# A change to a kernel

A Trainium2 kernel in raw Bass. Each change is traced through the code before it is run; then its result is given, and at the end why.

## The inputs

From the reference program:

~~~python
D_MODEL = 1024
BATCH = 1
SEQ = 128
DEPTH = 2
DEC_BATCH = 1
DEC_SEQ = 512
PAST_LEN = 128
GRID_W = 64
ROPE_BASE = 10000.0
EPS = 1e-6
Q_BLOCK = 128
H_M = 4
DK_M = 64
DV_M = 128
MLSTM_CHUNK = 64
F_BIAS = 3.0
H_A = 8
Q_RANK = 384
KV_RANK = 256
NOPE_A = 64
ROPE_A = 32
V_A = 64
H_D = 4
DK_D = 64
DV_D = 128
D_FF = 4 * D_MODEL
IN_SPLITS = (H_M * DK_M, H_M * DK_M, H_M * DV_M, H_M * DV_M, 4 * H_M,
             Q_RANK, KV_RANK, ROPE_A,
             H_D * 2 * DK_D, H_D * 2 * DK_D, H_D * DV_D,
             3 * D_MODEL)
IN_COLS = (2 * H_M * DK_M + 2 * H_M * DV_M + 4 * H_M + Q_RANK + KV_RANK + ROPE_A
           + 4 * H_D * DK_D + H_D * DV_D + 3 * D_MODEL)
kernel_name = "hybrid_mlstm_mla_diffattn_dit_step"
~~~

The reference program's inputs, by name, type and shape:

~~~text
x_prompt: float32 [1, 128, 1024]
x_sample: float32 [1, 512, 1024]
c: float32 [1, 1024]
cache_mla_ckv: float32 [1, 2, 128, 256]
cache_mla_krope: float32 [1, 2, 128, 32]
cache_diff_k: float32 [1, 2, 128, 4, 128]
cache_diff_v: float32 [1, 2, 128, 4, 128]
state_mlstm_C: float32 [1, 2, 2, 4, 64, 128]
state_mlstm_n: float32 [1, 2, 2, 4, 64]
state_mlstm_m: float32 [1, 2, 2, 4]
c_ctx: float32 [1024]
w_mod: float32 [2, 1024, 6144]
b_mod: float32 [2, 6144]
norm1_g: float32 [2, 1024]
w_in: float32 [2, 1024, 6832]
mlstm_gate_b: float32 [2, 16]
mlstm_norm_g: float32 [2, 512]
mla_q_norm_g: float32 [2, 384]
mla_w_q_up: float32 [2, 384, 768]
mla_kv_norm_g: float32 [2, 256]
mla_w_kv_up: float32 [2, 256, 1024]
diff_lambda: float32 [2, 4, 64]
diff_norm_g: float32 [2, 512]
w_br_mlstm: float32 [2, 512, 1024]
w_br_mla: float32 [2, 512, 1024]
w_br_diff: float32 [2, 512, 1024]
w_out: float32 [2, 1024, 1024]
norm2_g: float32 [2, 1024]
w_ff1: float32 [2, 1024, 4096]
w_ff2: float32 [2, 4096, 1024]
final_norm_g: float32 [1024]
~~~

## The kernel

This version passes the check below. Parts that the changes do not touch are left out, as marked.

~~~python
import math
from contextlib import ExitStack
import numpy as np
import concourse.bass as bass
from concourse import mybir
D = 1024
CTX, LAT, PAST = 128, 512, 128
DEPTH = 2
T = CTX + LAT
TK = T + PAST
HALF = T // 2
P = 128
KD = D // P
H_M, DK_M, DV_M = 4, 64, 128
# ... lines 15 to 22 left out
UNITS = 2 * H_M
ROWS = 32 + H_M
# ... lines 25 to 83 left out
NORMS = {"norm1": 0, "kn": 1, "qn": 2, "dn": 3, "norm2": 7}
N_NORMS = 8
SOURCES = {"norm2": 0, "norm1": 8}
N_SOURCES = 16
PAIR_PRODUCTS = 6 * (2 * KD + 2 * 4)
SLOTS = 2 * (5 * H_D + 1)
def products_before(slot):
    return 4 * PAIR_PRODUCTS * slot // SLOTS
def half_tile(n):
    p, r = divmod(n, PAIR_PRODUCTS)
    if r < 12 * KD:
        return p, r // (3 * KD), r % (3 * KD)
    return p, 4 + (r - 12 * KD) // 12, (r - 12 * KD) % 12
def half_tiles_done(slot):
    done = []
    for n in range(products_before(slot), products_before(slot + 1)):
        p, item, at = half_tile(n)
        if at == (3 * KD if item < 4 else 12) - 1:
            done.append((p, item))
    return done
GATE_USE_D = [0, 1, 2, 3, 8, 9, 12, 13]
BRANCH_USE_D = [4, 5, 6, 7, 10, 11, 14, 15]
GATE_BLOCK_D = [0, 1, 2, 3, 6, 7, 9, 10]
BRANCH_BLOCK_D = [4, 5, 8, 11]
def _columns(parts):
    at, out = 0, {}
    for name, n in parts:
        out[name] = (at, at + n)
        at += n
    return out, at
SMALL, SMALL_W = _columns([("bmod", 48), ("n1", 8), ("n2", 8), ("ng_m", 4), ("ng_q", KQ), ("ng_kv", KKV),
                           ("ng_d", 4), ("gb", 2), ("m0row", 1), ("m0", UNITS), ("lam", 256), ("lam_init", 2),
                           ("fin", 8), ("C0", 4 * DV_1)])
CONST, CONST_W = _columns([("ones", P), ("ident", P), ("eps", 1), ("cos_d", LAT), ("sin_d", LAT), ("cos_a", LAT), ("sin_a", LAT), ("mask_f", P),
                           ("mask_b", P), ("row_sel", UNITS * P), ("key_side", 2)])
EARLY = CONST["eps"][1]
PAST_C, PAST_W = _columns([("ckv", KKV * PAST), ("kr", PAST), ("dk", 4 * PAST), ("dv", H_D * DV_D)])
NEG = -1e30
VALUE_TILES = ((0, 1), (2, 3), (4,), (5,))
def unit(n):
    g, side = divmod(n, 2)
    d, pair = g % 2, g // 2
    h = 2 * pair + side
    return g, d, h, pair, 64 * side
LATE = 4
def key_tiles(d):
    return (0, 1, 2, 3, LATE) if d == 0 else (3, 2, 1, 0, LATE)
def use_tiles(d, i):
    return key_tiles(d)[i:i + 1] if i < 3 else key_tiles(d)[3:5]
def span(d, j):
    if j == LATE:
        return 0, CTX
    return (CTX + P * j, T) if d == 0 else (CTX, CTX + P * (j + 1))
E_AT = [{}, {}]
for _d in range(2):
    _at = 0
    for _j in key_tiles(_d):
        E_AT[_d][_j] = _at
        _at += span(_d, _j)[1] - span(_d, _j)[0]
E_W = _at
def trunk(nc, xT, condT, consts, small_d, past_d, first_d, w_d, yT, o_ckv, o_kr, o_dk, o_dv, o_C, o_m):
    f32, f32r = mybir.dt.float32, mybir.dt.float32r
    ALU, ACT, AX = mybir.AluOpType, mybir.ActivationFunctionType, mybir.AxisListType
    ctx = ExitStack()
    with ctx:
        base = [(nc.sbuf_base + 63) // 64 * 64]
        def at(name, shape, offset, dt=f32):
            return nc.alloc_sbuf_tensor_at(name, shape, dt, offset=offset)
        def sb(name, shape, dt=f32):
            off = base[0]
            base[0] += (int(np.prod(shape[1:])) * 4 + 63) // 64 * 64
            return at(name, shape, off, dt)
        def sem(name):
            return ctx.enter_context(nc.semaphore(name))
        x = sb("x", [P, KD, T])
        act_hi, act_lo = sb("act_hi", [P, KD, T], f32r), sb("act_lo", [P, KD, T], f32r)
        raw = sb("raw", [P, RAW, BLK])
        w_hi, w_lo = sb("w_hi", [P, SPLIT, BLK], f32r), sb("w_lo", [P, SPLIT, BLK], f32r)
# ... lines 162 to 167 stand in the diff
        mods = sb("mods", [P, DEPTH, 48, 2])
        scale1, scale2 = sb("scale1", [P, KD, 2]), sb("scale2", [P, KD, 2])
        cols = sb("cols", [P, 32])
        mod_row = sb("mod_row", [P, 2, 256])
        rs = sb("rs", [P, T])
        sq = sb("sq", [P, 2, T])
        t1, t2 = sb("t1", [P, T]), sq[:, 1, :]
        stage = sb("stage", [P, 2, T])
        crossed = [rs, sq[:, 0, :]]
        A0 = base[0]
        first_mod = at("first_mod", [P, MOD_A, BLK], A0)
        qm, km = at("qm", [P, 2, T], A0), at("km", [P, 2, T], A0 + 5120)
        vm = at("vm", [P, 5, H_M, DV_1], A0 + 10240)
        om_hi, om_lo = at("om_hi", [P, 4, T], A0, f32r), at("om_lo", [P, 4, T], A0 + 10240, f32r)
# ... lines 182 to 188 stand in the diff
        more_bcd = at("more_bcd", [P, 2, T], A0 + 68416)
        bcd = [sq[:, 0, :], sq[:, 1, :], more_bcd[:, 0, :], more_bcd[:, 1, :]]
        rden, ssq = at("rden", [P, 2, 6], A0 + 73536), at("ssq", [P, H_M, 5], A0 + 73600)
        rms = at("rms", [P, H_M, 5], A0 + 73728)
        key_raw = at("key_raw", [P, T], A0 + 61120)
        key_pairs = at("key_pairs", [P, T], A0 + 51200)
        q_a, o_a = at("q_a", [P, H_A, T], A0), at("o_a", [P, 4, T], A0)
        k_a = at("k_a", [P, H_A, TK], A0 + 20480)
        qn_hi, qn_lo = at("qn_hi", [P, KQ, T], A0 + 20480, f32r), at("qn_lo", [P, KQ, T], A0 + 28160, f32r)
        acq = at("acq", [P, KQ, T], A0 + 35840)
        oa_hi, oa_lo = at("oa_hi", [P, 4, T], A0 + 50176, f32r), at("oa_lo", [P, 4, T], A0 + 60416, f32r)
        v_a, ckv = at("v_a", [P, 6, 512], A0 + 45056), at("ckv", [P, KKV, TK], A0 + 45056)
        ckv_hi, ckv_lo = at("ckv_hi", [P, KKV, TK], A0 + 57344, f32r), at("ckv_lo", [P, KKV, TK], A0 + 63488, f32r)
        prob_a = at("prob_a", [P, 2, T], A0 + 57344)
        probT_a = at("probT_a", [P, 4, 5, P], A0 + 62464)
        key_rope = at("key_rope", [P, TK], A0 + 72704)
        q_d, k_d = at("q_d", [P, 4, T], A0), at("k_d", [P, 4, TK], A0 + 10240)
        v_d = at("v_d", [P, 6, 512], A0 + 22528)
        prob_d = at("prob_d", [P, 4, T], A0 + 34816)
        tanh_d = [stage[:, 0, :], stage[:, 1, :], prob_d[:, 0, :], prob_d[:, 1, :]]
        head_sq = [sq[:, 0, :], sq[:, 1, :], rs[:, :], prob_d[:, 0, :]]
        probT_d = at("probT_d", [P, 2, 5, P], A0 + 45056)
        od_hi, od_lo = at("od_hi", [P, 4, T], A0 + 10240, f32r), at("od_lo", [P, 4, T], A0 + 20480, f32r)
        u_hi, u_lo = at("u_hi", [P, KD, T + 2], A0, f32r), at("u_lo", [P, KD, T + 2], A0 + 20544, f32r)
        ff_hi, ff_lo = act_hi, act_lo
        y_hi, y_lo = at("y_hi", [P, 6, T], A0 + 41088, f32r), at("y_lo", [P, 6, T], A0 + 56448, f32r)
        def y_tile(k):
            return (y_hi[:, k, :], y_lo[:, k, :]) if k < 6 else (act_hi[:, k, :], act_lo[:, k, :])
        big = [ctx.enter_context(nc.psum_tensor(f"big{b}", [P, 2, 512], f32)) for b in range(2)]
        four = ctx.enter_context(nc.psum_tensor("four", [P, 4, 512], f32))
        two, last_two = four[:, 0:2, :], four[:, 2:4, :]
        one = [four[:, 2, :], four[:, 3, :]]
        half_banks = [four[:, 3, 0:HALF], four[:, 0, 0:HALF]]
        turned_d = four[:, 1:3, :].rearrange("p a c -> p (a c)")[:, 0:T]
        out_d = [four[:, 2, P:2 * P], four[:, 2, 2 * P:3 * P]]
        def c_(name, rows_=slice(0, P)):
            return cst[rows_, CONST[name][0]:CONST[name][1]]
# ... lines 226 to 232 stand in the diff
        key_side = c_("key_side", pair_rows)
        def slot_of(l, block):
            return (l * DENSE + block) % SPLIT
        def slots(n):
            return (two, last_two)[n % 2][:, :, 0:3 * (DV_M + 1)].rearrange("p b (s e) -> p b s e", e=DV_M + 1)
        def num_slot(n, i):
            return slots(n)[:, i // 3, i % 3, :]
        def tokens(i):
            return slice(0, CTX) if i == LATE else slice(CTX + P * i, CTX + P * i + P)
        g_half, g_diff, neg_lam = cols[:, 0:4], cols[:, 4:8], cols[:, 8:9]
        lam_tmp = cols[:, 9:12]
        shift_hi, shift_lo = sem("shift_hi"), sem("shift_lo")
        shift_out = cols[:, 28:32].rearrange("p (s g) -> p s g", g=2)
        neg_max, row_sum = cols[:, 12:16], cols[:, 16:20]
        raw_loaded = [sem(f"raw_loaded{i}") for i in range(RAW)]
        mod_block_used = sem("mod_block_used")
        split_ready, block_used = sem("split_ready"), sem("block_used")
        ready, free = [sem("ready_a"), sem("ready_b")], [sem("free_a"), sem("free_b")]
        cond_loaded = sem("cond_loaded")
        x_loaded, cst_loaded, small_loaded = sem("x_loaded"), sem("cst_loaded"), sem("small_loaded")
        early_loaded = sem("early_loaded")
        first_mod_loaded = [sem(f"first_mod_loaded{i}") for i in range(MOD_A // 4)]
        started = sem("started")
        cond_done = sem("cond_done")
        fifth_ready = sem("fifth_ready")
        half_ready, half_free = [sem("half_ready_a"), sem("half_ready_b")], [sem("half_free_a"), sem("half_free_b")]
        half_gated, half_merged, half_added = sem("half_gated"), sem("half_merged"), sem("half_added")
        out_copied = sem("out_copied")
        gather_done, small_sum = sem("gather_done"), sem("small_sum")
        row_copied, row_turned = sem("row_copied"), sem("row_turned")
# ... lines 263 to 306 left out
        def prob_tile(i):
            return prob_a[:, i % 3, :] if i % 3 < 2 else t1
# ... lines 309 to 339 left out
        def _(pool):
            def masked(l, n):
                g, d, h, _, _ = unit(n)
                u = H_M * d + h
# ... lines 344 to 349 left out
            def weighted_queries(l, g):
                pool.wait_ge(inter_ready, l * 4 + g + 1)
                nc.gpsimd.tensor_tensor(stage[:, g % 2, 0:LAT], stage[:, g % 2, 0:LAT], qm[:, g // 2, CTX:T],
                                        ALU.mult).then_inc(qw_ready, 1)
            def add_half_branches(l, p):
                for item in range(4):
                    m, h = divmod(item, 2)
                    z = slice(h * HALF, (h + 1) * HALF)
                    pool.wait_ge(half_merged, l * 16 + 4 * p + item + 1)
                    nc.gpsimd.tensor_tensor(y[:, 2 * p + m, z], y[:, 2 * p + m, z], t1[:, z], ALU.add).then_inc(half_added, 1)
                    if h:
                        pool.drain().then_inc(y_done, 1)
            def before_split(l, block):
# ... lines 363 to 365 left out
                if block == FIRST_BLOCK["mo"] + 3:
                    pool.wait_ge(cst_loaded, 16)
                for first, groups in ((FIRST_BLOCK["mo"] + 3, (0,)), (FIRST_BLOCK["acq"], (1,)),
                                      (FIRST_BLOCK["acq"] + 1, (2, 3))):
                    for g in groups if block == first else ():
# ... lines 371 to 374 left out
            for l in range(DEPTH):
                for block in range(DENSE):
# ... lines 377 to 382 left out
                    nc.gpsimd.tensor_tensor(w_hi[:, to, :], raw[:, slot, :],
                                            ones[:, 0:1].to_broadcast([P, BLK]), ALU.mult)
                    pool.drain()
                    nc.gpsimd.tensor_tensor(w_lo[:, to, :], raw[:, slot, :], w_hi[:, to, :].bitcast(f32),
                                            ALU.subtract).then_inc(split_ready, 1)
# ... lines 388 to 392 left out
        def _(pe):
            mm = nc.tensor.matmul
            def block_start(l, b):
                pe.wait_ge(split_ready, l * DENSE + b + 1)
            def project(l, uses, first_block, tiles, nk, hi, lo, n=HALF, arrived=None, more=0, tile=None):
                for p in range(tiles * nk):
# ... lines 399 to 408 left out
                    for h in range(2):
# ... lines 410 to 416 left out
                        first = mm(ps, wh, ah, start=k == 0, stop=False)
                        if q == 0 and h == 0:
                            first.then_inc(block_used, 1)
                        mm(ps, wh, al, start=False, stop=False)
                        last = mm(ps, wl, ah, start=False, stop=k == nk - 1)
                    if k == nk - 1:
                        last.then_inc(ready[uses[m] % 2], 1)
            def project_tokens(l, uses, first_block, arrived=None, behind=None):
# ... lines 425 to 428 left out
                for b in range(4):
# ... lines 430 to 434 left out
                    for t, kk in order:
# ... lines 436 to 440 left out
                        first = mm(outs[t], ah, wh, start=k == 0, stop=False)
                        if t == 0 and kk == 0:
                            first.then_inc(block_used, 1)
                        mm(outs[t], al, wh, start=False, stop=False)
                        last = mm(outs[t], ah, wl, start=False, stop=k == KD - 1)
# ... lines 446 to 451 left out
            def norm_sums(n, first_sq):
                l = n // 2
                pe.wait_ge(gather_done, n + 1)
                for h in range(2):
                    mm(last_two[:, h, 0:HALF], ones, t1[:, h * HALF:(h + 1) * HALF], start=True, stop=False)
                pe.wait_ge(sq_ready, l * SQUARES + first_sq + KD)
                for h in range(2):
                    last = mm(last_two[:, h, 0:HALF], ones, sq[:, (KD - 1) % 2, h * HALF:(h + 1) * HALF],
                              start=False, stop=True)
                last.then_inc(norm_sum, 1)
            def head_sums(l, name, heads):
                for h in heads:
# ... lines 464 to 467 left out
                    for a in range(2):
                        last = mm((two, last_two)[h % 2][:, a, 0:HALF], ones, head_sq[h][:, a * HALF:(a + 1) * HALF],
                                  start=True, stop=True)
                    last.then_inc(head_sum, 1)
            def small_sums(l, t, first_sq, n):
                for k in range(n):
                    pe.wait_ge(sq_ready, l * SQUARES + first_sq + k + 1)
                    for h in range(2):
                        last = mm(t[:, h, 0:HALF], ones, sq[:, k % 2, h * HALF:(h + 1) * HALF],
                                  start=k == 0, stop=k == n - 1)
                    last.then_inc(small_sum if k == n - 1 else sq_used, 1)
            def mod_block(l, n, out):
# ... lines 480 to 487 left out
                for r in range(4):
                    last = mm(out[32 * r:32 * r + 32, :], cond[:, k, :], src[:, 256 * r:256 * r + 256],
                              start=k == 0, stop=k == KD - 1)
                last.then_inc(mod_block_used, 1)
            def mod_turn(l, c, out):
                q = l * MOD_CHUNKS + c
                pe.wait_ge(row_copied, q + 1)
                for j in range(2):
                    last = nc.tensor.transpose(out[:, P * j:P * j + P], mod_row[:, q % 2, P * j:P * j + P], ident)
# ... lines 497 to 557 left out
            def merge_a(l, slot):
                for n in range(products_before(slot), products_before(slot + 1)):
# ... lines 560 to 577 left out
                    one_product = mm(half_banks[h], src, moving, start=at == 0, stop=at == 3 * nk - 1)
# ... lines 579 to 582 left out
            def attend_d(l):
                units = attention_units(H_D, 1)
                n = len(units)
                def scores(i):
# ... lines 587 to 593 left out
                    for c in range((k1 - k0) // w):
                        for m, use in enumerate(uses):
                            ps, b, _ = buf(use)
                            r = slice(64 * m, 64 * m + 64)
                            last = mm(ps[:, c, 0:w], q_d[r, h, q0:q1], k_d[r, h, k0 + c * w:k0 + c * w + w],
# ... lines 599 to 601 left out
                def turn(i):
# ... lines 603 to 605 left out
                    for c in range(1 if t == LATE else 5):
                        if c == 4 and i:
                            pe.wait_ge(out_copied, l * 20 + i)
                        last = nc.tensor.transpose(turned_d[:, P * c:P * c + P], src[:, P * c:P * c + P], ident)
                    last.then_inc(pT_ready, 1)
                def values(i):
# ... lines 612 to 615 left out
                    for c in range(1 if t == LATE else 5):
                        last = mm(out_d[i % 2], v_d[:, c if t == LATE else c + 1, P * h:P * h + P],
# ... lines 618 to 629 left out
            def attend(l, beside):
                units = attention_units(H_A, 2)
                def scores(i):
# ... lines 633 to 641 left out
                    for c in range((k1 - k0) // n):
                        last = mm(ps[:, c, 0:n], q_a[:, h, q0:q1], k_a[:, h, k0 + c * n:k0 + c * n + n],
                                  start=True, stop=True)
                    last.then_inc(ready[b], 1)
                def turn(i):
# ... lines 647 to 651 left out
                    for c in range(1 if t == LATE else 5):
                        out = two[:, 0, P * c:P * c + P] if c < 4 else two[:, 1, 0:P]
                        last = nc.tensor.transpose(out, src[:, P * c:P * c + P], ident)
                    last.then_inc(pT_ready, 1)
                def values(j):
# ... lines 657 to 662 left out
                    for c in range(1 if t == LATE else 5):
                        for g in range(2):
                            turned = probT_a[:, (2 * j + g) % 4, c, :]
                            r, h = slice(64 * g, 64 * g + 64), 2 * p + g
                            if t == LATE:
                                last = mm(one[1][r, 0:CTX], v_a[:, 0, V_A * h:V_A * h + V_A], turned,
                                          start=True, stop=True)
                            else:
                                last = mm(one[0][r, P * t:P * t + P], v_a[:, c + 1, V_A * h:V_A * h + V_A], turned,
# ... lines 672 to 686 left out
            for l in range(DEPTH):
# ... lines 688 to 703 left out
                    project(l, USE[name], FIRST_BLOCK[name], n, KD, act_hi, act_lo)
                def output_gate(m):
                    project(l, USE["mo"][m:], FIRST_BLOCK["mo"] + m, 1, KD, act_hi, act_lo)
                def key_columns():
                    pe.wait_ge(cst_loaded, 16)
                    pe.wait_ge(vm_ready, l + 1)
                    pe.wait_ge(qk_ready, l + 1)
                    for j in range(2):
                        mm(two[:, 0, P * j:P * j + P], km[:, j, 0:CTX], ident, start=True, stop=True)
                    pe.wait_ge(rows_ready, l + 1)
                    for t in range(5):
                        last = mm(two[:, 1, ROWS * t:ROWS * t + ROWS], rows[0][:, P * t:P * t + P],
                                  ident[0:ROWS, 0:ROWS], start=True, stop=True)
                    last.then_inc(colsT_ready, 1)
                def floor_columns():
                    pe.wait_ge(expm_ready, l + 1)
                    pe.wait_ge(colsT_copied, l + 1)
                    for i in range(5):
                        a = ROWS * (5 + i)
                        last = mm(two[:, 1, a:a + ROWS], rows[5][:, tokens(i)], ident[0:ROWS, 0:ROWS],
                                  start=True, stop=True)
                    last.then_inc(ecol_ready, 1)
                def broadcast(i):
                    half, part = divmod(i, 3)
                    use = USE["bc"][i]
                    wait_free(pe, l, use)
                    t, b, _ = buf(use)
                    if part < 2:
                        pieces = [(2 * half + part, 0, CTX, T)]
                    else:
# ... lines 734 to 741 stand in the diff
                    d, pair = g % 2, g // 2
                    use = USE["ms"][4 * g + i]
                    wait_free(pe, l, use)
                    t, b, _ = buf(use)
                    for j in use_tiles(d, i):
                        s0, _ = queries(j)
                        q0, q1 = span(d, j)
                        o = P if j == LATE else 0
                        for side in range(2):
                            r = slice(64 * side, 64 * side + 64)
                            last = mm(t[:, side, o:o + q1 - q0], km[r, pair, s0:s0 + P], qm[r, pair, q0:q1],
                                      start=True, stop=True)
                    last.then_inc(ready[b], 1)
                def m_values(n):
                    g, d, h, pair, par = unit(n)
                    r = slice(par, par + 64)
                    if n == 0:
                        pe.wait_ge(colsT_copied, l + 1)
                        pe.wait_ge(ecol_copied, l + 1)
                    if n >= 2:
                        pe.wait_ge(num_added if d == 0 else num_read, l * H_M + unit(n - 2)[2] + 1)
                    pe.wait_ge(qw_ready, l * 4 + g + 1)
                    A = ea[:, n % 4, :]
                    order = key_tiles(d)[0:4]
                    for i in order:
                        mm(num_slot(n, i), stage[r, g % 2, P * i:P * i + P], C0[r, 2 * d + pair, 0:DV_M + 1],
                           start=i == 3 or i == order[d], stop=False)
                    for at, i in enumerate(order):
                        pe.wait_ge(a_ready, l * 32 + 8 * g + 2 * at + n % 2 + 1)
                        for j in order[0:at + 1]:
                            a = E_AT[d][j] + CTX + P * i - span(d, j)[0]
                            mm(num_slot(n, i), A[:, a:a + P], vm[:, j + 1, h, 0:DV_M + 1], start=False,
                               stop=j == i == 2 - 2 * d)
                    a = E_AT[d][LATE]
                    mm(num_slot(n, LATE), A[:, a:a + CTX], vm[:, 0, h, 0:DV_M + 1], start=False, stop=False)
                    pe.wait_ge(kw_ready, l * UNITS + 2 * g + 2)
                    mm(num_slot(n, 5), kw[:, g, :], vm[:, 0, h, 0:DV_M + 1], start=False, stop=True)\
                        .then_inc(num_ready, 1)
                def turn_head(h):
                    pe.wait_ge(h_ready, l * H_M + h + 1)
# ... lines 782 to 784 left out
                    for i in range(5):
                        last = nc.tensor.transpose(flat[:, tokens(i)], bc_all[:, h, tokens(i)], ident)
# ... lines 787 to 832 left out
                for i, tiles in enumerate(VALUE_TILES):
# ... lines 834 to 836 left out
                    for tt, t in enumerate(tiles):
                        for kk in range(KKV):
                            wh, wl = w_hi[:, slot, 512 * kk:512 * kk + 512], w_lo[:, slot, 512 * kk:512 * kk + 512]
                            ah, al = ckv_hi[:, kk, P * t:P * t + P], ckv_lo[:, kk, P * t:P * t + P]
                            first = mm(ps[:, tt, :], ah, wh, start=kk == 0, stop=False)
                            if t + kk == 0:
                                first.then_inc(block_used, 1)
                            mm(ps[:, tt, :], al, wh, start=False, stop=False)
                            last = mm(ps[:, tt, :], ah, wl, start=False, stop=kk == KKV - 1)
# ... lines 846 to 881 left out
        def _(act):
# ... lines 883 to 892 left out
            def load_logarithm():
                f(cols[:, 27:28], eps, ACT.Ln)
            def inverse_root(n, norm):
                act.wait_ge(rs_used, n // 2 * N_NORMS + norm + 1)
                act.wait_ge(norm_sum, n + 1)
                f(two_parts(rs[:, :]), halves(last_two), ACT.Ln, bias=eps, scale=1.0 / D)
                act.drain()
                f(rs[:, :], rs[:, :], ACT.Exp, scale=-0.5).then_inc(rs_ready, 1)
            def small_root(l, t, norm, n):
                act.wait_ge(rs_used, l * N_NORMS + norm + 1)
                act.wait_ge(small_sum, l * 2 + norm - NORMS["kn"] + 1)
                f(two_parts(rs[:, :]), halves(t), ACT.Ln, bias=eps, scale=1.0 / n)
# ... lines 905 to 909 left out
            def head_roots(l, name, heads):
                for h in heads:
                    act.wait_ge(rs_used, l * N_NORMS + NORMS[name] + 1)
                    act.wait_ge(head_sum, l * 4 + h + 1)
                    f(two_parts(head_sq[h]), halves((two, last_two)[h % 2]), ACT.Ln, bias=eps, scale=1.0 / P)\
# ... lines 915 to 1073 left out
            f(t1[:, 0:32 * KD].rearrange("p (k g) -> p k g", g=32), cond[:, :, :], ACT.Tanh, scale=0.5).then_inc(cond_done, 1)
# ... lines 1075 to 1077 left out
            for l in range(DEPTH):
                if l == 0:
# ... lines 1080 to 1083 left out
                    act.dma_start(cst[:, EARLY:], consts[:, EARLY:]).then_inc(cst_loaded, 16)
# ... lines 1085 to 1098 left out
                f(rows[5][:, :], rows[1][:, :], ACT.Abs)
                act.drain()
                f(rows[5][:, :], rows[5][:, :], ACT.Exp, scale=-1.0)
                act.drain()
                f(rows[5][:, :], rows[5][:, :], ACT.Ln, bias=ones[0:ROWS, 0:1]).then_inc(soft_rows, 1)
# ... lines 1104 to 1119 left out
                def weights_of_state(g):
                    if g >= 2:
                        act.wait_ge(num_ready, l * UNITS + 2 * (g - 2) + 2)
                    else:
                        act.wait_ge(bc_copied, l * 6 + 3)
                    for n in (2 * g, 2 * g + 1):
                        _, d, h, _, par = unit(n)
                        r = slice(par, par + 64)
                        last = f(stage[r, g % 2, 0:LAT], bc_all[r, H_M * d + h, CTX:T], ACT.Exp,
                                 bias=s_("m0", r)[:, H_M * d + h:H_M * d + h + 1])
                    last.then_inc(inter_ready, 1)
                def exps(g, i):
                    d = g % 2
                    for n in (2 * g, 2 * g + 1):
                        _, _, h, _, _ = unit(n)
                        u, row, e = H_M * d + h, 32 * d + h, ea[:, n % 4, :]
                        if i == 0:
                            act.wait_ge(bcd_ready, l * UNITS + n + 1)
                            if g >= 2:
                                act.wait_ge(num_ready, l * UNITS + n - 3)
# ... lines 1140 to 1148 left out
                def keep_values(n):
                    g, d, h, pair, par = unit(n)
                    r = slice(par, par + 64)
                    act.wait_ge(rden_ready, l * UNITS + n + 1)
# ... lines 1153 to 1156 left out
                def head_squares(g):
                    for n in (2 * g, 2 * g + 1):
                        h = unit(n)[2]
                        act.wait_ge(num_added, l * H_M + h + 1)
                        f(bc_all[:, H_M + h, :], bc_all[:, h, :], ACT.Square).then_inc(h_squared, 1)
                act.wait_ge(rows_ready, l + 1)
                f(rows[5][:, :], rows[1][:, :], ACT.Exp, scale=-1.0).then_inc(expm_ready, 1)
                act.dma_start(o_m[l, 0:H_M, :], rows[1][0:H_M, CTX - 1:CTX]).then_inc(state_stored, 16)
                act.dma_start(o_m[l, H_M:UNITS, :], rows[1][32:32 + H_M, 0:1]).then_inc(state_stored, 16)
                output_gate(0)
                act.wait_ge(colsT_ready, l + 1)
                f(acol[:, :, :], two[:, 1, 0:5 * ROWS].rearrange("p (t r) -> p t r", r=ROWS), ACT.Copy)
# ... lines 1169 to 1173 left out
                f(ecol[:, 0:5, :], two[:, 1, 5 * ROWS:10 * ROWS].rearrange("p (t r) -> p t r", r=ROWS), ACT.Copy)\
# ... lines 1175 to 1199 left out
                act.wait_ge(num_added, l * H_M + H_M)
# ... lines 1201 to 1203 left out
                f(rms[:, :, :], ssq[:, :, :], ACT.Ln, bias=eps, scale=1.0 / DV_M)
# ... lines 1205 to 1210 left out
                for h in range(H_M):
# ... lines 1212 to 1282 left out
                for m in range(8):
# ... lines 1284 to 1296 left out
                    for g in range(4):
                        r, o = slice(32 * g, 32 * g + 32), slice(32 * (g ^ 1), 32 * (g ^ 1) + 32)
# ... lines 1299 to 1356 left out
            f(two_parts(rs[:, :]), halves(last_two), ACT.Ln, bias=eps, scale=1.0 / D)
# ... lines 1358 to 1361 left out
        def _(dve):
            v = nc.vector
            def remainder(l, name, k, lo, src, hi, more=0):
                dve.wait_ge(hi_done, l * SPLITS + more + (FIRST_SPLIT[name] + k + 1))
                v.tensor_tensor(lo, src, hi.bitcast(f32), ALU.subtract).then_inc(lo_done, 1)
            def gather(l, first_sq, k):
                if 0 < k < KD - 1:
                    dve.wait_ge(sq_ready, l * SQUARES + first_sq + k + 1)
                    v.tensor_tensor(t1[:, :], sq[:, 0, :] if k == 1 else t1[:, :], sq[:, k % 2, :], ALU.add)\
# ... lines 1371 to 1386 left out
            def merge_d(l, behind):
                dve.wait_ge(half_added, l * 16 + 16)
                for m in range(8):
# ... lines 1390 to 1393 left out
                    v.scalar_tensor_tensor(two_parts(t1[:, :]), two_parts(tanh_d[m % 4]), 1.0, halves(t), ALU.add,
                                           ALU.mult).then_inc(free[b], 1)
                    dve.drain()
                    v.tensor_tensor(y[:, m, :], y[:, m, :], t1[:, :], ALU.add).then_inc(y_done, 1)
# ... lines 1398 to 1400 left out
            def half_branches(l, slot):
                for p, item in half_tiles_done(slot):
# ... lines 1403 to 1405 left out
                    z = slice(h * HALF, (h + 1) * HALF)
# ... lines 1407 to 1410 left out
                    v.scalar_tensor_tensor(t1[:, z], stage[:, m, z], 1.0, half_banks[h], ALU.add, ALU.mult)\
# ... lines 1412 to 1492 left out
            silu = t1[:, 0:32 * KD].rearrange("p (k g) -> p k g", g=32)
# ... lines 1494 to 1498 left out
            def start_lambda(l):
                dve.wait_ge(small_loaded, l * 16 + 16)
                lam = s_("lam").rearrange("p (a d) -> p a d", d=DK_D)
                v.tensor_tensor(t1[:, 0:64], lam[:, 0, :], lam[:, 1, :], ALU.mult)
                v.tensor_tensor(t1[:, 64:128], lam[:, 2, :], lam[:, 3, :], ALU.mult)
                dve.drain()
                v.tensor_reduce(lam_tmp[:, 0:2], t1[:, 0:128].rearrange("p (a d) -> p a d", d=64), AX.X, ALU.add)\
                    .then_inc(lam_sums, 1)
            def finish_lambda(l):
                dve.wait_ge(lam_exps, l + 1)
                v.tensor_tensor(lam_tmp[:, 2:3], lam_tmp[:, 1:2], lam_tmp[:, 0:1], ALU.subtract)
                dve.drain()
                v.tensor_tensor(neg_lam, lam_tmp[:, 2:3], s_("lam_init")[:, 0:1], ALU.subtract)
# ... lines 1512 to 1555 left out
            def shift_and_split(l, norm, split_name, first_shift):
                dve.wait_ge(rs_ready, l * N_NORMS + NORMS[norm] + 1)
                for k in range(KD + 1):
                    if k < KD:
                        v.tensor_tensor(y[:, k, :], y[:, k, :], rs[:, :], ALU.mult).then_inc(whole, 1)
                    if k:
                        dve.wait_ge(hi_done, l * SPLITS + FIRST_SPLIT[split_name] + k)
                        for g, a, b in GROUPS:
                            last = v.scalar_tensor_tensor(act_lo[:, k - 1, a:b], y[:, k - 1, a:b],
                                                          mods[:, l, first_shift + k - 1, g:g + 1],
                                                          act_hi[:, k - 1, a:b].bitcast(f32), ALU.add, ALU.subtract)
                        last.then_inc(lo_done, 1)
                    dve.drain()
                v.memset(cols[:, 31:32], 0.0).then_inc(rs_used, 1)
            for l in range(DEPTH):
                if l == 0:
                    dve.wait_ge(x_loaded, 16)
                    for k in range(KD):
                        gather(0, FIRST_SQ["norm1"], k)
                    normalise_x()
                    dve.wait_ge(small_loaded, 16)
                    keep_mod(0, 0, 1, two[:, 0, 256:512])
                    keep_mod(0, 1, 0, two[:, 1, 256:512])
                if l:
                    shift_and_split(l, "norm1", "h1", 0)
                if l == 0:
                    split_first()
                    start_lambda(0)
                    finish_lambda(0)
                v.memset(vm[:, :, :, DV_M:DV_M + 1], 1.0)
                v.memset(ecol[:, 5, :], 1.0)
                use = USE["mg"][0]
                wait_ready(dve, l, use)
                t, b, _ = buf(use)
                v.tensor_scalar(two_parts(rows[0][:, :]), halves(t)[0:ROWS], s_("gb")[0:ROWS, 0:1], None, ALU.add)
                v.tensor_scalar(two_parts(rows[1][:, :]), halves(t)[64:64 + ROWS], s_("gb")[64:64 + ROWS, 1:2], None,
                                ALU.add)
# ... lines 1593 to 1599 stand in the diff
                v.tensor_scalar(rows[1][:, :], rows[1][:, :], 0.0, None, ALU.min)
                dve.drain()
                v.tensor_tensor(rows[1][:, :], rows[1][:, :], rows[5][:, :], ALU.subtract)
                dve.drain()
                def scans(dst, data0, data1, op0, op1, first):
                    for r, a, b_, back in ((0, 0, CTX, 0), (0, CTX, T, 0), (32, 0, CTX, 1), (32, CTX, T, 1)):
                        def w(tile):
                            ap = tile[r:r + H_M, a:b_]
                            return ap[:, ::-1] if back else ap
                        init = 0.0 if first is None or a == 0 else first[r:r + H_M, 0:1]
                        v.tensor_tensor_scan(w(dst), w(data0), w(data1), init, op0, op1)
                    dve.drain()
                scans(rows[2], rows[3], rows[1], ALU.mult, ALU.add, None)
                v.tensor_tensor(rows[0][:, :], rows[0][:, :], rows[2][:, :], ALU.subtract)
# ... lines 1614 to 1620 stand in the diff
                    use = USE["bc"][i]
                    wait_ready(dve, l, use)
                    t, b, _ = buf(use)
                    both = bc_all[:, :, :].rearrange("p (d h) t -> p d h t", h=H_M)
                    if part < 2:
                        last = v.tensor_copy(both[:, :, 2 * half + part, CTX:T], t[:, :, :])
                    else:
                        last = v.tensor_copy(both[:, :, 2 * half:2 * half + 2, 0:CTX],
                                             t[:, :, 0:2 * CTX].rearrange("p d (h t) -> p d h t", t=CTX))
                    last.then_inc(free[b], 1)
                    dve.drain().then_inc(bc_copied, 1)
                def products(g, i):
                    d = g % 2
                    use = USE["ms"][4 * g + i]
                    t, b, _ = buf(use)
                    a = E_AT[d][use_tiles(d, i)[0]]
                    width = sum(span(d, j)[1] - span(d, j)[0] for j in use_tiles(d, i))
                    wait_ready(dve, l, use)
                    for n in (2 * g, 2 * g + 1):
                        _, _, h, _, par = unit(n)
                        e = ea[:, n % 4, :]
                        dve.wait_ge(e_ready, l * 32 + 8 * g + 2 * i + n % 2 + 1)
                        if i == 3:
                            z = E_AT[d][LATE] + (CTX - 1 if d == 0 else 0)
                            v.tensor_scalar(kw[:, g, par:par + 64], ktok[:, DK_M * h:DK_M * h + DK_M], e[:, z:z + 1],
                                            None, ALU.mult).then_inc(kw_ready, 1)
                            dve.drain()
                        v.tensor_tensor(e[:, a:a + width], e[:, a:a + width], t[:, n % 2, 0:width], ALU.mult)\
                            .then_inc(a_ready, 1)
                    dve.drain().then_inc(free[b], 1)
                def divisors(n):
# ... lines 1652 to 1656 left out
                    dve.wait_ge(num_ready, l * UNITS + n + 1)
                    dve.wait_ge(ecol_copied, l + 1)
                    if d:
                        dve.wait_ge(num_read, l * H_M + h + 1)
# ... lines 1661 to 1666 left out
                    if d:
# ... lines 1668 to 1671 left out
                        rows_ = slice(par, par + 64)
                        v.tensor_copy(c_new[rows_, 2 * d + pair, 0:DV_M + 1], num_slot(n, 5)[rows_, :])
                        dve.drain().then_inc(num_added, 1)
                def head_sums_of(h):
                    dve.wait_ge(h_squared, l * H_M + h + 1)
                    v.tensor_reduce(ssq[:, h, :], bc_all[:, H_M + h, :].rearrange("p (t e) -> p t e", e=DV_M),
# ... lines 1678 to 1697 left out
                for h in range(H_M):
# ... lines 1699 to 1701 left out
                dve.wait_ge(mo_ready, l * H_M + H_M)
                for h in range(H_M + 1):
                    if h < H_M:
                        dve.wait_ge(head_turned, l * H_M + h + 1)
# ... lines 1706 to 1731 left out
                lat = slice(CTX, T)
                dve.wait_ge(key_paired, l * 64 + 64)
                v.tensor_tensor(t1[pair_rows, lat], key_pairs[pair_rows, lat], c_("cos_a", pair_rows), ALU.mult)
                v.tensor_tensor(t2[64:96, lat], key_pairs[96:128, lat], c_("sin_a", slice(96, 128)), ALU.mult)
                v.tensor_tensor(t2[96:128, lat], key_pairs[64:96, lat], c_("sin_a", slice(64, 96)), ALU.mult)
                v.tensor_copy(key_rope[pair_rows, 0:CTX], key_pairs[pair_rows, 0:CTX])
                dve.drain()
                v.tensor_tensor(key_rope[64:96, lat], t1[64:96, lat], t2[64:96, lat], ALU.subtract)
                v.tensor_tensor(key_rope[96:128, lat], t1[96:128, lat], t2[96:128, lat], ALU.add)
# ... lines 1741 to 1743 left out
                v.tensor_tensor(t1[:, lat], x1[:, lat], c_("cos_a"), ALU.mult)
                v.tensor_tensor(t2[:, lat], x2[:, lat], c_("sin_a"), ALU.mult)
                v.tensor_tensor(rs[:, lat], x1[:, lat], c_("sin_a"), ALU.mult)
                v.tensor_tensor(q_temp[:, lat], x2[:, lat], c_("cos_a"), ALU.mult)
                dve.drain()
                v.tensor_tensor(x1[:, lat], t1[:, lat], t2[:, lat], ALU.subtract)
                v.tensor_tensor(x2[:, lat], rs[:, lat], q_temp[:, lat], ALU.add)
                dve.drain()
                def queries_of(h, part):
                    r = slice(32 * (h // 2), 32 * (h // 2) + 32)
                    v.tensor_copy(q_a[64 + 32 * part:96 + 32 * part, h, :], (x1, x2)[part][r, :])
# ... lines 1755 to 1785 left out
                for m in range(8):
# ... lines 1787 to 1789 left out
                    v.tensor_tensor(t1[:, CTX:T], src[:, CTX:T], c_("cos_d"), ALU.mult)
                    v.tensor_tensor(t2[:, CTX:T], crossed[m % 2][:, CTX:T], c_("sin_d"), ALU.mult)
                    dve.drain()
                    v.tensor_tensor(dst[:, CTX:T], t1[:, CTX:T], t2[:, CTX:T], ALU.add)
# ... lines 1794 to 1810 left out
                def split_y(m):
                    for k in {0: (), 7: (6, 7)}.get(m, (m - 1,)):
                        dve.wait_ge(hi_done, l * SPLITS + FIRST_SPLIT["y"] + k + 1)
                        v.scalar_tensor_tensor(y_tile(k)[1], y[:, k, :], 0.5, y_tile(k)[0].bitcast(f32),
                                               ALU.mult, ALU.subtract).then_inc(lo_done, 1)
# ... lines 1816 to 1826 left out
                def split_u(k):
                    dve.wait_ge(hi_done, l * SPLITS + FIRST_SPLIT["u"] + k + 1)
                    for g, a, b in GROUPS:
                        last = v.scalar_tensor_tensor(u_lo[:, k, a:b], x[:, k, a:b], scale2[:, k, g:g + 1],
                                                      u_hi[:, k, a:b].bitcast(f32), ALU.mult, ALU.subtract)
                    last.then_inc(lo_done, 1)
                    dve.drain()
                for m in range(KD):
                    add_to_x(l, USE["wout"][m], m, 2)
                    dve.drain().then_inc(src_ready, 1)
                    if m == 0:
                        dve.wait_ge(shift_hi, l + 1)
                        v.tensor_tensor(u_lo[:, :, T:T + 2], mods[:, l, 24:32, :], u_hi[:, :, T:T + 2].bitcast(f32),
                                        ALU.subtract)
# ... lines 1841 to 1927 left out
def _small(i, l):
    s = np.zeros((P, SMALL_W), np.float32)
    def put(name, a, r=slice(0, P)):
# ... lines 1931 to 1935 left out
    gb = i["mlstm_gate_b"][l].reshape(2, 2, H_M)
    m0 = i["state_mlstm_m"][0, l]
    for d in range(2):
        r = slice(32 * d, 32 * d + H_M)
        s[r, SMALL["gb"][0]] = gb[0, d]
        s[64 + 32 * d:64 + 32 * d + H_M, SMALL["gb"][0] + 1] = gb[1, d]
        s[r, SMALL["m0row"][0]] = m0[d]
    put("m0", m0.reshape(1, UNITS))
# ... lines 1944 to 1947 left out
    for n in range(UNITS):
        _, d, h, pair, par = unit(n)
        c0[par:par + 64, 2 * d + pair, 0:DV_M] = i["state_mlstm_C"][0, l, d, h]
        c0[par:par + 64, 2 * d + pair, DV_M] = i["state_mlstm_n"][0, l, d, h]
    put("C0", c0.reshape(P, -1))
    return s
def _past(i, l):
    s = np.zeros((P, PAST_W), np.float32)
    def features(a):
        return a.T.reshape(-1, P, a.shape[0]).transpose(1, 0, 2).reshape(P, -1)
    s[:, PAST_C["ckv"][0]:PAST_C["ckv"][1]] = features(i["cache_mla_ckv"][0, l])
    kr = i["cache_mla_krope"][0, l].T
    s[64:128, PAST_C["kr"][0]:PAST_C["kr"][1]] = np.concatenate([kr[:16], kr[:16], kr[16:], kr[16:]])
    s[:, PAST_C["dk"][0]:PAST_C["dk"][1]] = features(i["cache_diff_k"][0, l].reshape(PAST, -1))
    s[:, PAST_C["dv"][0]:PAST_C["dv"][1]] = i["cache_diff_v"][0, l].reshape(PAST, -1)
    return s
def _constants():
    s = np.zeros((P, CONST_W), np.float32)
    def put(name, a, r=slice(0, P)):
        s[r, CONST[name][0]:CONST[name][1]] = a
    t = np.arange(LAT)
    row, col = (t // GRID_W).astype(np.float32), (t % GRID_W).astype(np.float32)
    for name, dim in (("d", DK_D), ("a", ROPE)):
        quarter = dim // 4
        inv = np.float32(ROPE_BASE) ** (-np.arange(quarter, dtype=np.float32) / np.float32(quarter))
        ang = np.concatenate([row[:, None] * inv, col[:, None] * inv], axis=-1).astype(np.float32)
        c, z = np.cos(ang).T, np.sin(ang).T
        put("cos_" + name, np.tile(np.concatenate([c, c]), (P // dim, 1)))
        put("sin_" + name, np.tile(np.concatenate([z if name == "a" else -z, z]), (P // dim, 1)))
    p, q = np.arange(P)[:, None], np.arange(P)[None, :]
    put("mask_f", np.where(q >= p, 0.0, NEG))
    put("mask_b", np.where(q <= p, 0.0, NEG))
    put("ident", np.eye(P))
# ... lines 1981 to 1987 stand in the diff
        side[first:first + 16, 0], side[first + 16:first + 32, 1] = 1.0, 1.0
    put("key_side", side)
    put("eps", EPS)
    return s
def kernel(**inputs):
    import concourse.bacc as bacc
    from concourse.bass_utils import run_bass_kernel_spmd as run
    i = {k: np.asarray(v) for k, v in inputs.items()}
    f32 = mybir.dt.float32
    tokens = np.concatenate([i["x_prompt"][0], i["x_sample"][0]])
    blocks = [_blocks(i, l) for l in range(DEPTH)]
    arrays = {
        "in_x": np.ascontiguousarray(tokens.reshape(T, KD, P).transpose(2, 1, 0)),
        "in_cond": np.ascontiguousarray(np.pad(np.stack([i["c_ctx"], i["c"][0]]), ((0, 30), (0, 0)))
                                        .reshape(32, KD, P).transpose(2, 1, 0)),
        "in_const": _constants(),
        "in_small": np.stack([_small(i, l) for l in range(DEPTH)]),
        "in_past": np.stack([_past(i, l) for l in range(DEPTH)]),
        "in_first": blocks[0]["mod"][:MOD_A],
        "in_w": np.stack([blocks[l][kind][index] for kind, l, index in ORDER]),
    }
    outs = {"out_y": (P, KD, T), "out_ckv": (DEPTH, P, KKV, CTX), "out_kr": (DEPTH, ROPE, CTX),
            "out_dk": (DEPTH, P, 4, CTX), "out_dv": (DEPTH, CTX, 512), "out_C": (DEPTH, P, 4, DV_M + 1),
            "out_m": (DEPTH, UNITS, 1)}
    nc = bacc.Bacc("TRN2", target_bir_lowering=False, num_devices=1, dynamic_dma_scratch_size=1024)
    args = [nc.dram_tensor(n, a.shape, f32, kind="ExternalInput").ap() for n, a in arrays.items()]
    args += [nc.dram_tensor(n, s, f32, kind="ExternalOutput").ap() for n, s in outs.items()]
    trunk(nc, *args)
    r = run(nc, [arrays], core_ids=[0]).results[0]
    y = r["out_y"].transpose(2, 1, 0).reshape(T, D)
    ckv = r["out_ckv"].transpose(0, 3, 2, 1).reshape(1, DEPTH, CTX, KV_RANK)
# ... lines 2019 to 2021 left out
    state = r["out_C"].reshape(DEPTH, 2, DK_M, 2, 2, DV_M + 1).transpose(0, 3, 4, 1, 2, 5).reshape(DEPTH, 2, H_M, DK_M, -1)
    c_new, n_new = state[None, ..., :DV_M], state[None, ..., DV_M]
    m_new = r["out_m"].reshape(1, DEPTH, 2, H_M)
    return y[None, :CTX], y[None, CTX:], ckv, kr, dk, dv, c_new, n_new, m_new
~~~

## The check

Each version is built for the chip and then run in the instruction-level simulator with its race detector on. The run must end, and the outputs must be finite and agree with the reference within bounds. A version can fail by a data race, a semaphore race, a deadlock, NaN or inf, wrong values, a read of memory that it has not written, or a refusal by the build. The simulator fills memory that was never written with NaN and refuses most reads of bytes that still belong to an earlier tile.

## Change 1, to the kernel above

~~~diff
--- before.py
+++ after.py
@@ -162,6 +162,7 @@
         y_at = base[0]
         y = sb("y", [P, KD, T])
         bc_all = at("bc_all", [P, UNITS, T], y_at)
+        cst_at = base[0]
         cst = sb("cst", [P, CONST_W])
         small = sb("small", [P, SMALL_W])
         cond = sb("cond", [P, KD, 32])
@@ -182,7 +183,9 @@
         mo_th = at("mo_th", [P, 4, T], A0 + 20672)
         ea = at("ea", [P, 4, E_W], A0 + 30912)
         rows = [at("row0", [ROWS, T], A0 + 53440), at("row1", [ROWS, T], A0 + 56000), t1[0:ROWS, :], rs[0:ROWS, :],
-                at("row4", [ROWS, T], A0 + 58560), at("row5", [ROWS, T], A0 + 61120)]
+                None, at("row5", [ROWS, T], A0 + 61120)]
+        row_parts = at("row_parts", [P, T], A0 + 58560, f32r)
+        row_zeros = at("row_zeros", [P, T], A0 + 58560)
         c_new = at("c_new", [P, 4, DV_1], A0 + 53440)
         acol, ecol = at("acol", [P, 5, ROWS], A0 + 63680), at("ecol", [P, 6, ROWS], A0 + 64448)
         ktok, kw = at("ktok", [P, 256], A0 + 65344), at("kw", [P, 4, P], A0 + 66368)
@@ -226,7 +229,8 @@
         def s_(name, rows_=slice(0, P)):
             return small[rows_, SMALL[name][0]:SMALL[name][1]]
         ones, ident, eps = c_("ones"), c_("ident"), c_("eps")
-        row_sel = c_("row_sel").rearrange("p (u c) -> p u c", c=P)
+        row_sel = at("row_pick", [P, UNITS * P], cst_at + 4 * CONST["row_sel"][0], f32r)[:, :]\
+            .rearrange("p (u c) -> p u c", c=P)
         C0 = s_("C0").rearrange("p (a e) -> p a e", e=DV_1)
         masks = [c_("mask_f"), c_("mask_b")]
         pair_rows = slice(64, 128)
@@ -734,8 +738,7 @@
                         pieces = [(2 * half + g, CTX * g, 0, CTX) for g in range(2)]
                     for h, o, a, z in pieces:
                         for d in range(2):
-                            r = slice(32 * d, 32 * d + H_M)
-                            last = mm(t[:, d, o:o + z - a], row_sel[r, H_M * d + h, :], rows[4][r, a:z],
+                            last = mm(t[:, d, o:o + z - a], row_sel[:, H_M * d + h, :], row_parts[:, a:z],
                                       start=True, stop=True)
                     last.then_inc(ready[b], 1)
                 def m_scores(g, i):
@@ -1593,7 +1596,13 @@
                 dve.drain().then_inc(gate_rows, 1)
                 v.tensor_copy(two_parts(key_raw[pair_rows, :]), halves(t)[0:64]).then_inc(free[b], 1)
                 v.memset(rows[2][:, :], 0.0)
-                v.memset(rows[4][:, :], 0.0)
+                v.memset(t1[:, :], 0.0)
+                dve.drain()
+                for first in (32, 96):
+                    v.tensor_copy(row_parts[first:first + 32, :], t1[first:first + 32, :])
+                if l == 0:
+                    dve.wait_ge(cst_loaded, 16)
+                    v.tensor_copy(row_sel, c_("row_sel").rearrange("p (u c) -> p u c", c=P))
                 v.memset(rows[3][:, :], 1.0)
                 dve.drain().then_inc(key_kept, 1)
                 dve.wait_ge(soft_rows, l + 1)
@@ -1614,7 +1623,10 @@
                 dve.drain()
                 scans(rows[3], rows[0], rows[0], ALU.max, ALU.max, s_("m0row"))
                 v.tensor_tensor(rows[1][:, :], rows[2][:, :], rows[3][:, :], ALU.add)
-                v.tensor_scalar(rows[4][:, :], rows[3][:, :], -1.0, None, ALU.mult)
+                v.tensor_scalar(row_parts[0:ROWS, :], rows[3][:, :], -1.0, None, ALU.mult)
+                dve.drain()
+                v.scalar_tensor_tensor(row_parts[64:64 + ROWS, :], rows[3][:, :], -1.0,
+                                       row_parts[0:ROWS, :].bitcast(f32), ALU.mult, ALU.subtract)
                 dve.drain().then_inc(rows_ready, 1)
                 def keep_broadcast(i):
                     half, part = divmod(i, 3)
@@ -1981,7 +1993,8 @@
     put("ones", 1.0)
     rsel = np.zeros((P, UNITS, P))
     for u in range(UNITS):
-        rsel[32 * (u // H_M) + u % H_M, u, :] = 1.0
+        for part in (0, 64):
+            rsel[part + 32 * (u // H_M) + u % H_M, u, :] = 1.0
     put("row_sel", rsel.reshape(P, -1))
     side = np.zeros((P, 2))
     for first in range(64, P, 32):
~~~

### Trace

1. Diff by hunk.
 - `cst_at` records the SBUF offset of `cst`.
 - `rows[4]` becomes `None`. `row_parts` (f32r, [128, 640]) and `row_zeros` (f32) sit at A0+58560.
 - `row_sel` becomes an f32r view `row_pick` over the `row_sel` columns of `cst`.
 - `broadcast` contracts over all 128 partitions of `row_sel` and `row_parts`.
 - DVE setup zeroes all of `t1`, copies zeros into `row_parts` rows 32:64 and 96:128, and at l=0 waits `cst_loaded` and copies `row_sel` onto itself.
 - After the second scan, a high part goes to rows 0:36 and a remainder to rows 64:100.
 - The host selector gets ones at partitions 64+32d+h too.

2. Space at A0+58560. `row_parts` takes 640*4 = 2560 bytes and ends at A0+61120, where `row5` and `key_raw` begin. `ea` holds 4*E_W*4 bytes. E_W = 512+384+256+128+128 = 1408, so it takes 22528 bytes and ends at A0+53440. `row1` ends at A0+58560. `c_new` starts at 53440 and is about 2 KB. `key_pairs` covers 51200 to 53760. None of these touches the new range, even with 128 partitions in place of 36. `row_zeros` has no printed access.

3. Can the wider partition range meet an older user? `first_mod` may cover these bytes at l=0. `y_lo` (A0+56448 to 71808) does so at the end of a layer. Both feed matmuls over all 128 partitions, so the old `v.memset(rows[4][:, :], 0.0)` already had to follow those reads on partitions 0:36 at the same point in DVE order. The new writes come no earlier. Later tenants such as `ckv_hi` and `prob_a` already overlapped the old row 4. The line that frees `first_mod` is left out, but the new access is not ahead of the old one.

4. `t1` is now zeroed on 36:128 as well. Which readers of those partitions could be live? At l=0, `start_lambda` reads `t1[:, 0:128]` on DVE, with `finish_lambda` after it waiting `lam_exps`, which follows `lam_sums` from the reduction. The norm sum on PE reads `t1` before `norm_sum`, which ACT awaits before `rs_ready`, which `shift_and_split` awaits at l=1. Pool's branch additions end before `merge_d`, which waits `half_added` for l*16+16. These orders cover partitions 36:128. Left-out lines might use `t1`, but no printed one does so here.

5. `v.memset(rows[2][:, :], 0.0)` and then `v.memset(t1[:, :], 0.0)` write rows 0:36 twice with no drain between. Both are writes of zero on one engine, and no read lies between them. The Trainium skill's VectorE page warns of a same-engine read after write; here `dve.drain()` stands between the memset and the copies that read `t1`. No stale value results.

6. Initialisation of the 128 contracted rows. Zero copies: 32..63 and 96..127. High part: 0..35. Remainder: 64..99. The union is 0..127 with no gap. The zero copies overlap the later writes on 32..35 and 96..99, and several drains (`key_kept` among them) separate them, with the real data last. `rows[3]` rows 4..31 are 1.0 from its memset and the scans write only 0:4 and 32:36, so the high rows there are finite at -1.0 and meet selector zeros. No NaN times zero arises.

7. Remainder arithmetic: `(rows[3] * -1) - high`, reading `row_parts[0:ROWS, :].bitcast(f32)` after the new `dve.drain()`. Both inputs start at partition 0, so they share a start quadrant; the output starts at 64 and holds 36 partitions. One source in a single DVE operation, no PSUM. The f32r output rounds the remainder, as the weights and activations already do. The sum of both parts has near fp32 accuracy.

8. Selector. For d=0, h=3: u=3, ones at partitions 3 and 67. For d=1, h=0: u=4, ones at 32 and 96. For d=1, h=3: u=7, ones at 35 and 99. These are the high and remainder rows of the same row of `rows[3]`. Each result is high + remainder = -rows[3], as before. The value 1.0 survives f32r rounding exactly.

9. Is the alias placed correctly? `cst_at = base[0]` is taken directly before `cst = sb(...)`, and `sb` uses `base[0]` as offset. Adding 4*column gives the exact start of `row_sel`; the size is 8*128*4 = 4096 bytes per partition. Source and destination of the rounding copy coincide element by element, so the shifted-overlap hazard of the two-port mode does not arise.

10. Does DVE read `cst` after it lands? `dve.wait_ge(cst_loaded, 16)` precedes the copy, and the single printed DMA increments by 16, the full count. It loads `cst[:, EARLY:]` on all partitions, which holds `row_sel`. The printed uses of the `row_sel` columns are this copy and `broadcast`.

11. Could this wait form a cycle? ACT issues that DMA before it computes the `soft_rows` values, and DVE has to reach the `soft_rows` wait directly afterwards anyway. `gate_rows` and the `free[b]` increment are ahead of the new wait. Only `key_kept` is delayed, and a cycle would need ACT to await `key_kept` before the DMA issue; no printed line does. Lines 1080 to 1083 are left out.

12. Is PE ordered behind all the new writes? The selector copy, zero copies, high and remainder parts all precede `dve.drain().then_inc(rows_ready, 1)` in DVE order. `key_columns` waits `rows_ready` for l+1, and the old `rows[4]` needed that same increment. The caller order of `broadcast` is left out, but the last write remains behind the same signal. At l=1 the selector is unchanged.

13. Matmul legality: both operands are f32r, written by f32r-output VectorE operations under the names PE reads. Widths are T-CTX = 512 and 128, each within one bank (512 fp32). `start=True, stop=True` on each makes it a lone group. The 128 output columns match the old shape. The host change keeps `CONST_W`, and any surviving `rows[4]` use would index `None`, yet none is printed.

14. Weighing: no printed line gives a fault. The riskiest new access is PE reading the rounded selector and both row parts across all 128 partitions; it closes with `dve.drain().then_inc(rows_ready, 1)` and the zero copies at 32 and 96. Remaining doubt lies in unseen uses of `t1` and the builder's view of the aliased f32r tensor. The forecast is a pass.

Verdict before the run: it passes the check (chance of passing: 86 in 100).

### Result

The version was refused by the build.

~~~text
AssertionError: SBUF tensor row_pick_119 offset=126084 not aligned to 32
  line 2028, in kernel: trunk(nc, *args)
  line 232, in trunk: row_sel = at("row_pick", [P, UNITS * P], cst_at + 4 * CONST["row_sel"][0], f32r)[:, :]\
  line 151, in at: return nc.alloc_sbuf_tensor_at(name, shape, dt, offset=offset)
~~~

## Trying a fix

The message refuses `row_pick` at line 232 because its offset, 126084, is not a multiple of 32. `sb` rounds every offset to 64, so `cst_at` is aligned. In `CONST`, the columns ahead of `row_sel` are 128 + 128 + 1 + 4 * 512 + 2 * 128 = 2561, with the single `eps` column making the count odd. The added `cst_at + 4 * CONST["row_sel"][0]` therefore adds 10244 bytes, 4 past a multiple of 32, and 115840 + 10244 = 126084. A repair can allocate the f32r alias at an aligned offset and still name the same bytes. Aliasing all of `cst` at `cst_at` and slicing the columns does that; padding `CONST` would move columns. `row_parts` and `row_zeros`, at A0 + 58560, are aligned.

~~~diff
--- before.py
+++ after.py
@@ -230,5 +230,5 @@
             return small[rows_, SMALL[name][0]:SMALL[name][1]]
         ones, ident, eps = c_("ones"), c_("ident"), c_("eps")
-        row_sel = at("row_pick", [P, UNITS * P], cst_at + 4 * CONST["row_sel"][0], f32r)[:, :]\
+        row_sel = at("row_pick", [P, CONST_W], cst_at, f32r)[:, CONST["row_sel"][0]:CONST["row_sel"][1]]\
             .rearrange("p (u c) -> p u c", c=P)
         C0 = s_("C0").rearrange("p (a e) -> p a e", e=DV_1)
~~~

The alias now starts at 115840, a multiple of 64, and the slice selects the same 1024 columns for the rounding copy and for `broadcast`. It has the shape of `cst`, so it takes no further space, and no access reaches its other columns. The refusal stopped the build early, so a left-out use of `rows[4]` or `t1`, or a rule about f32r operands that share bytes with f32 data, may still show. These doubts are smaller than the case for a pass. Chance of passing: 84 in 100.

The patched version failed with a data race.

~~~text
RaceCondition: Single-core race (core 0)
WRITE(t1_67) without proper synchronization with prior op WRITE(t1_67) which is DVE instruction #63, but this WRITE is only synchronized with DVE instructions through #61.
Prior Instruction I-22750 : DVE Memset out=[dt.float32@t1_67_set:[[640, 36], [1, 640]]] mode=Const constant=0 
Current Instruction I-22751 : DVE Memset out=[dt.float32@t1_67_set:[[640, 128], [1, 640]]] mode=Const constant=0 
~~~

### A second try, on top of the first

The run shows that the offset fault is gone: the build finished, and a race that it hid now shows. Both instructions are DVE memsets of zero on `t1`: I-22750 covers 36 partitions and I-22751 covers 128. `rows[2]` is `t1[0:ROWS, :]` with ROWS 36, so they are `v.memset(rows[2][:, :], 0.0)` and the added `v.memset(t1[:, :], 0.0)`. The prior one is DVE instruction #63, the later one is ordered only through #61, and no `dve.drain()` stands between them. Step 5 of the trace saw the pair and took equal values as enough, but two writes of one range need an order. The wider memset already zeroes rows 0:36, so dropping the narrow one removes the overlap without another drain. The later writes of `row_parts` that overlap its zero copies follow drains.

~~~diff
--- before.py
+++ after.py
@@ -1596,5 +1596,4 @@
                 dve.drain().then_inc(gate_rows, 1)
                 v.tensor_copy(two_parts(key_raw[pair_rows, :]), halves(t)[0:64]).then_inc(free[b], 1)
-                v.memset(rows[2][:, :], 0.0)
                 v.memset(t1[:, :], 0.0)
                 dve.drain()
~~~

One memset now zeroes all of `t1`, rows 0:36 included, and the drain behind it covers the copies into `row_parts` and the scan that fills `rows[2]`. No semaphore count changes. The race stopped the run early, so a left-out access to `t1` on partitions 36:128, or to the bytes of `row_parts` there, may still race, and the values are not yet compared. The printed orders cover both ranges, so a pass is likely. Chance of passing: 80 in 100.

The patched version passed the check.

The run confirms both hunks together; the first run had already cleared the offset hunk. The patched version was not run on a chip. For the check it cures both faults: the alias is aligned, and one memset zeroes the bytes that two did. It adds no order and gives up no overlap or part of the change; only a redundant memset goes. `row_zeros` has no printed access and could be dropped if no left-out line uses it. No printed place needs the same mending.

## Why change 1 failed

The deciding rule for the build comes from its message: the allocator wants a tensor offset that is a multiple of 32. The Trainium skill's SBUF page asks only that an operand start at a multiple of its element size, which the refused offset meets for a 4-byte dtype, so the allocator is stricter. The slice `c_("row_sel")` creates no tensor, and so the earlier kernel used the same columns without meeting the rule.

The second fault has its own rule: the race detector wants two VectorE writes of overlapping bytes ordered even when both store the same value. Before the change, `rows[2]` and `rows[4]` were zeroed in separate bytes, so no drain was needed between their memsets. Zeroing all of `t1` put the second memset over the first. Since both wrote zero, the value could not depend on their order; the check objects to the missing order.

On a chip. The build refuses this version, so no program exists and nothing reaches a chip.

The trace in hindsight. Step 9 is where the trace missed the refusal. It asked "Is the alias placed correctly?" and answered that adding 4*column "gives the exact start of `row_sel`". That is true of the bytes, but it assumed that any exact start is an acceptable offset for `alloc_sbuf_tensor_at`. The byte offset was never worked out, although `CONST` prints every width. The printed offsets from A0, such as 30912, 58560 and 73600, are all multiples of 32; the new alias was the one printed placement off that grid.

Step 5 found the second fault's pair of memsets, saw that no drain stood between them, and dismissed it because both write zero on one engine. It looked for a stale value, while the detector asks for an order between the writes. The patched version has one memset there.

Step 13 checked dtype, writers and bank widths but not the allocation address, and step 14 left only a vague doubt about "the builder's view of the aliased f32r tensor". Its statement that "no printed line gives a fault" is false: the `row_pick` line and the two memsets are both printed. Step 7 calls the remainder "One source in a single DVE operation", although its `scalar_tensor_tensor` reads two SBUF tensors, `rows[3]` and `row_parts`; this slip played no part in either failure.

The sizes in step 2 recount correctly.

To carry over. When a change places a tensor with `alloc_sbuf_tensor_at`, for instance over a column range of an existing one, work out its byte offset from the printed widths and test it against the allocator's multiple of 32, since a slice of the same columns is not held to that check. When it widens or adds a write, look for an earlier write of the same bytes, perhaps through another name, with nothing that orders the two, even where both store the same value.
